# A change to a kernel

A Trainium2 kernel in Tile for eight cores. Each change is traced through the code before it is run; then its result is given, and at the end why.

## The inputs

From the reference program:

~~~python
D_MODEL = 2048
BATCH = 1
SEQ = 256
DEPTH = 1
BW = D_MODEL // 4
N_BRANCH = 3
HG_HEADS = 4
HG_DIM = BW // HG_HEADS
HG_CHUNK = 16
S5_GROUP = 16
S5_GROUPS = BW // S5_GROUP
S5_STATE = 64
DT_MIN = 0.001
DT_MAX = 0.1
SB_HEADS = 4
SB_DIM = BW // SB_HEADS
SB_BLOCK = 128
D_FF = 256 * ((8 * D_MODEL // 3 + 255) // 256)
CONV_W = 3
EPS = 1e-6
IN_COLS = 8 * BW + N_BRANCH * D_MODEL
kernel_name = "hybrid_hgrn2_s5_stickbreak_block"
_drawn_inputs = setup_float32
def setup_float32(seed: int = 0) -> dict:
    key = jax.random.key(0)
    ks = jax.random.split(key, 24)
    f32 = jnp.float32
    nrm = lambda k, shape, s: jax.random.normal(k, shape, f32) * s
    gain = lambda k, shape: 1.0 + 0.02 * jax.random.normal(k, shape, f32)
    return {
        "x": nrm(ks[0], (BATCH, SEQ, D_MODEL), 1.0),
        "w_in": nrm(ks[1], (DEPTH, D_MODEL, IN_COLS), D_MODEL ** -0.5),
        "norm_mix_g": gain(ks[2], (DEPTH, D_MODEL)),
        "hg_lb_logits": nrm(ks[3], (DEPTH, BW), 0.1),
        "hg_norm_g": gain(ks[4], (DEPTH, BW)),
        "s5_a_re": -0.5 + nrm(ks[5], (DEPTH, S5_GROUPS, S5_STATE), 0.01),
        "s5_a_im": math.pi * jnp.arange(S5_STATE, dtype=f32) + nrm(ks[6], (DEPTH, S5_GROUPS, S5_STATE), 0.01),
        "s5_b_re": nrm(ks[7], (DEPTH, S5_GROUPS, S5_STATE, S5_GROUP), (2 * S5_GROUP) ** -0.5),
        "s5_b_im": nrm(ks[8], (DEPTH, S5_GROUPS, S5_STATE, S5_GROUP), (2 * S5_GROUP) ** -0.5),
        "s5_c_re": nrm(ks[9], (DEPTH, S5_GROUPS, S5_GROUP, S5_STATE), (2 * S5_STATE) ** -0.5),
        "s5_c_im": nrm(ks[10], (DEPTH, S5_GROUPS, S5_GROUP, S5_STATE), (2 * S5_STATE) ** -0.5),
        "s5_d": nrm(ks[11], (DEPTH, BW), 1.0),
        "s5_log_dt": jax.random.uniform(ks[12], (DEPTH, S5_GROUPS), f32, math.log(DT_MIN), math.log(DT_MAX)),
        "s5_w_glu": nrm(ks[13], (DEPTH, BW, 2 * BW), BW ** -0.5),
        "sb_q_g": gain(ks[14], (DEPTH, SB_DIM)),
        "sb_k_g": gain(ks[15], (DEPTH, SB_DIM)),
        "w_branch": nrm(ks[16], (DEPTH, N_BRANCH, BW, D_MODEL), BW ** -0.5),
        "w_out": nrm(ks[17], (DEPTH, D_MODEL, D_MODEL), D_MODEL ** -0.5),
        "norm_ffn_g": gain(ks[18], (DEPTH, D_MODEL)),
        "w_up": nrm(ks[19], (DEPTH, D_MODEL, 2 * D_FF), D_MODEL ** -0.5),
        "conv_w": nrm(ks[20], (DEPTH, CONV_W, 2 * D_FF), CONV_W ** -0.5),
        "w_down": nrm(ks[21], (DEPTH, D_FF, D_MODEL), D_FF ** -0.5),
    }
def setup_float32(seed=0):
    import zlib
    import numpy as np
    out = dict(_drawn_inputs(seed))
    spreads = {}
    factors = {'norm_mix_g': 3.145,
     'hg_norm_g': 8.0,
     's5_a_re': 64.0,
     's5_a_im': 45.656,
     's5_b_re': 64.0,
     's5_b_im': 63.28,
     's5_c_re': 63.4,
     's5_c_im': 64.0,
     's5_log_dt': 46.64,
     'sb_q_g': 24.622,
     'sb_k_g': 26.676,
     'norm_ffn_g': 11.202}
    for name, (base, spread) in spreads.items():
        noise = np.random.default_rng([zlib.crc32(name.encode()), seed]).standard_normal(out[name].shape)
        drawn = base * np.exp(spread * noise) if base else spread * noise
        out[name] = __import__('jax').numpy.asarray(drawn.astype(out[name].dtype))
    for name, factor in factors.items():
        out[name] = (out[name] * factor).astype(out[name].dtype)
    return out
def setup_inputs():
    return {k: jnp.asarray(v).astype(jnp.bfloat16) for k, v in setup_float32(0).items()}
~~~

## The kernel

This version passes the check below. Parts that the changes do not touch are left out, as marked.

~~~python
import math
import ml_dtypes
import numpy as np
import concourse.bass as bass
import concourse.tile as tile
from concourse import mybir
F32 = mybir.dt.float32
BF = mybir.dt.bfloat16
AF = mybir.ActivationFunctionType
OP = mybir.AluOpType
ALL8 = ("core_a", "core_b", "hbm")
HEADS = ("core_a", "core_b")
EPS = 1e-6
def input_shard_spec():
    return {
        "norm_ffn_g": (None, ALL8),
        "hg_norm_g": (None, HEADS),
        "s5_a_re": (None, ALL8, None),
        "s5_a_im": (None, ALL8, None),
# ... lines 20 to 23 left out
        "s5_d": (None, ALL8),
        "s5_log_dt": (None, ALL8),
# ... lines 26 to 30 left out
def _tables():
    b = ml_dtypes.bfloat16
    ident = np.eye(128, dtype=np.float32)
# ... lines 34 to 36 left out
    for h in LEVELS:
        same = (s // (2 * h)) == (t // (2 * h))
        masks.append(same & ((s % (2 * h)) < h) & ((t % (2 * h)) >= h))
        late = ((t % (2 * h)) >= h) & ((s % (2 * h)) >= h) & (s <= t)
        early = ((t % (2 * h)) < h) & ((s % (2 * h)) < h) & (s > t)
        spans.append(same & (late | early))
    masks.append(s == t)
    spans.append(s <= t)
    spans.append(s > t)
    masks = np.stack(masks, axis=1).astype(np.float32).reshape(128, 1024)
    spans = np.stack(spans, axis=1).astype(np.float32).reshape(128, 1152)
    strict = (s < t).astype(np.float32)
    tri = (s >= t).astype(np.float32)
# ... lines 50 to 56 left out
    bfa = ident.astype(b)
    bfc = np.concatenate([masks, spans, strict, tri], axis=1).astype(b)
    f32c = np.concatenate([gm.reshape(128, 8), gmc, np.tile(np.arange(256, dtype=np.float32), (128, 1))], axis=1)
    jt = np.stack([np.zeros((128, 1), np.float32), np.ones((128, 1), np.float32)])
    return bfa, bfc, f32c, jt
def kernel(tc, ins, outs):
    nc = tc.nc
    out = outs[0]
    G = [list(range(8))]
    PE, ACT, DVE, POOL, SP = nc.tensor, nc.scalar, nc.vector, nc.gpsimd, nc.sync
    bfa_np, bfc_np, f32c_np, jt_np = _tables()
    bfa_d = nc.inline_tensor(bfa_np, name="bfa")
    bfc_d = nc.inline_tensor(bfc_np, name="bfc")
# ... lines 70 to 75 stand in the diff
    from contextlib import ExitStack
    with ExitStack() as es:
        W = es.enter_context(tc.sbuf_pool(name="w", bufs=1))
        S = es.enter_context(tc.sbuf_pool(name="s", bufs=1))
        PS = es.enter_context(tc.psum_pool(name="ps", bufs=6))
        PG = es.enter_context(tc.psum_pool(name="pg", bufs=2))
        def ps(dt=F32, n=512):
            return PS.tile([128, n], dt, name="ps", tag="ps")
        def pg(dt=F32, n=512):
            return PG.tile([128, n], dt, name="pg", tag="pg")
        def sm(name, n=2):
            return S.tile([128, n], F32, name=name)
        def allgather(dst, src, pat, stream):
            with tc.collective(replica_groups=G, shared_outs=[dst], sems=1, stream=stream) as cc:
                (recv,) = cc.sems
                inc = cc.remote_dma_broadcast_einops(dst, src, remote_sem=recv, repeat=pat)
                cc.wait_inc(recv, inc, acquire=[dst])
        def alltoall(dst, src, pat, stream):
            with tc.collective(replica_groups=G, shared_outs=[dst], sems=1, stream=stream) as cc:
                (recv,) = cc.sems
                inc = cc.remote_dma_broadcast_einops(dst, src, remote_sem=recv, rearrange=pat)
                cc.wait_inc(recv, inc, acquire=[dst])
        chain = []
        def wdma(dst, src, depth=3):
            i = SP.dma_start(out=dst, in_=src)
            if len(chain) >= depth:
# ... lines 102 to 122 stand in the diff
        w_in = ins["w_in"]
        w_su = W.tile([128, 16, 64], BF, name="w_su")
        wdma(w_su[:], w_in[0, :, bass.ds(2048 + pid * 64, 64)].rearrange("(k p) c -> p k c", p=128), 9)
        w_pj = W.tile([128, 16, 512], BF, name="w_pj", tag="w_pj")
        for q4 in range(4):
            wdma(
# ... lines 129 to 150 stand in the diff
        ones_t, ones = ones, ones[:]
        POOL.memset(ones, 1.0)
        identf = W.tile([128, 128], F32, name="identf")
        identf_t, identf = identf, identf[:]
        POOL.tensor_copy(identf, ident)
        w_glu = W.tile([64, 8, 2, 128], BF, name="w_glu")
        for gu in range(2):
            wdma(
                w_glu[:, :, gu],
                ins["s5_w_glu"][0, :, bass.ds(gu * 512 + hd * 128, 128)].rearrange("(r p) c -> p r c", p=64),
            )
        bfc = W.tile([128, bfc_np.shape[1]], BF, name="bfc")
        wdma(bfc[:], bfc_d[:, :])
        masks, spans, strict, trib = bfc[:, 0:1024], bfc[:, 1024:2176], bfc[:, 2176:2304], bfc[:, 2304:2432]
        w_ga = []
        for b in range(3):
            t = W.tile([128, 16, 256], BF, name=f"w_ga{b}", tag=f"w_ga{b}")
            for q2 in range(2):
                wdma(
# ... lines 170 to 172 left out
            w_ga.append(t)
        w_br = W.tile([128, 12, 256], BF, name="w_br")
        for q2 in range(2):
            wdma(
                w_br[:, 6 * q2 : 6 * q2 + 6],
                ins["w_branch"][0].rearrange("b (k p) c -> p (b k) c", p=128)[:, 6 * q2 : 6 * q2 + 6],
            )
        xcol = W.tile([128, 2, 256], BF, name="xcol")
        wdma(xcol[:], x[0, :, bass.ds(pid * 256, 256)].rearrange("(h p) c -> p h c", p=128))
        w_o = W.tile([128, 16, 256], BF, name="w_o")
        for q2 in range(2):
            wdma(w_o[:, 8 * q2 : 8 * q2 + 8], ins["w_out"][0, 1024 * q2 : 1024 * q2 + 1024].rearrange("(k p) c -> p k c", p=128))
        w_upA = W.tile([128, 16, 640], BF, name="w_upA")
        w_upB = W.tile([128, 16, 768], BF, name="w_upB")
        def upload(dst, c0, n, src, pieces):
            st = 16 // pieces
            for q in range(pieces):
                wdma(
                    dst[:, st * q : st * q + st, c0 : c0 + n],
                    ins["w_up"][0, 128 * st * q : 128 * st * q + 128 * st, bass.ds(src + pid * 704, n)].rearrange("(k p) c -> p k c", p=128),
# ... lines 193 to 197 left out
        upload(w_upB, 384, 384, 5632 + 320, 4)
        POOL.dma_start(out=prow2[0:2], in_=ins["norm_ffn_g"][0].rearrange("(r c) -> r c", c=128))
        cw = ins["conv_w"]
        for gu in range(2):
            for t in range(3):
                POOL.dma_start(
                    out=prow2[2 + 15 * gu + 5 * t : 7 + 15 * gu + 5 * t],
                    in_=cw[0, t, bass.ds(gu * 5632 + pid * 704 + 64, 640)].rearrange("(i c) -> i c", c=128),
# ... lines 206 to 217 stand in the diff
        for c in range(2):
            for h in range(2):
                pt = ps(BF, 1024)
                for k in range(8):
                    PE.transpose(pt[:, 128 * k : 128 * k + 128], x_sb[:, h, 1024 * c + 128 * k : 1024 * c + 128 * k + 128], ident)
                DVE.tensor_tensor(
                    hT[:, 8 * c : 8 * c + 5, 128 * h : 128 * h + 128],
                    pt[:, 0:640].rearrange("p (k t) -> p k t", k=5),
                    mixg[:, 8 * c : 8 * c + 5].unsqueeze(2).to_broadcast([128, 5, 128]),
                    OP.mult,
                )
                for k in range(5, 8):
                    ACT.activation(
                        hT[:, 8 * c + k, 128 * h : 128 * h + 128],
                        pt[:, 128 * k : 128 * k + 128],
                        AF.Copy,
                        scale=mixg[:, 8 * c + k : 8 * c + k + 1],
                    )
        dtt, mag, th, tau = sm("dtt"), sm("mag"), sm("th"), sm("tau")
        ldx = S.tile([1, 4, 64], BF, name="ldx")
        DVE.tensor_copy(ldx[:], ldt[:].unsqueeze(2).to_broadcast([1, 4, 64]))
        one1 = S.tile([1, 1], BF, name="one1")
        DVE.memset(one1[:], 1.0)
# ... lines 241 to 250 stand in the diff
        DVE.tensor_scalar(rnd[:], tau[:], MAGIC, MAGIC, OP.add, OP.subtract)
# ... lines 252 to 257 stand in the diff
            DVE.tensor_scalar(turns[:, 0, i], tvec, tau[:, i : i + 1], 0.25, OP.mult, OP.add)
# ... lines 259 to 268 stand in the diff
        DVE.tensor_tensor(ni[:], mag[:], cs1[:, 2:4], OP.mult)
        DVE.tensor_tensor(den[:], lr, lr, OP.mult)
        DVE.tensor_tensor(tmp[:], li, li, OP.mult)
        DVE.tensor_tensor(den[:], den[:], tmp[:], OP.add)
        DVE.reciprocal(rden[:], den[:])
        t2 = sm("t2")
        DVE.tensor_tensor(zr[:], nr[:], lr, OP.mult)
        DVE.tensor_tensor(t2[:], ni[:], li, OP.mult)
        DVE.tensor_tensor(zr[:], zr[:], t2[:], OP.add)
        DVE.tensor_tensor(zr[:], zr[:], rden[:], OP.mult)
        t3 = sm("t3")
        DVE.tensor_tensor(zi[:], ni[:], lr, OP.mult)
        DVE.tensor_tensor(t3[:], nr[:], li, OP.mult)
        DVE.tensor_tensor(zi[:], zi[:], t3[:], OP.subtract)
# ... lines 283 to 293 stand in the diff
        for ri in range(2):
            for i in range(2):
                DVE.tensor_tensor(
                    be[:, ri, i],
                    bb[:, ri, i].unsqueeze(1).to_broadcast([128, 4, 16]),
                    gm[:, i].unsqueeze(2).to_broadcast([128, 4, 16]),
                    OP.mult,
# ... lines 301 to 307 stand in the diff
                OP.mult,
            )
# ... lines 310 to 366 stand in the diff
            ACT.copy(snd[:, 2 * h + 1, 0:128], snd[:, 2 * h, 128:256])
            ACT.copy(snd[:, 2 * h + 1, 128:256], snd[:, 2 * h, 0:128])
        rv = W.tile([128, 8, 256], F32, name="rv", tag="rv")
        alltoall(rv[:], snd[:], "R p S f -> S p R f", "pj")
        p_P, p_Q = ps(), ps()
        for i in range(2):
            PE.matmul(p_P[:, 256 * i : 256 * i + 256], lhsT=bT[:, 0, i], rhs=uT[:], start=True, stop=True)
            PE.matmul(p_Q[:, 256 * i : 256 * i + 256], lhsT=bT[:, 1, i], rhs=uT[:], start=True, stop=True)
        s5t = W.tile([128, 8, 512], BF, name="s5t", tag="x_sb")
# ... lines 376 to 378 left out
        cosT = cs[:, 0].rearrange("p a t -> p (a t)")
        sinT = cs[:, 1].rearrange("p a t -> p (a t)")
# ... lines 381 to 384 left out
        DVE.tensor_tensor(vr, m1, m2, OP.add)
        DVE.tensor_tensor(vi, m3, m4, OP.subtract)
        yr, yi = Pb, Qb
        DVE.tensor_tensor_scan(yr, rb[:], vr, 0.0, OP.mult, OP.add)
        DVE.tensor_tensor_scan(yi, rb[:], vi, 0.0, OP.mult, OP.add)
        prods = []
        for n_, (a_, t_, ci) in enumerate(((yr, cosT, 0), (yi, sinT, 1), (yr, sinT, 2), (yi, cosT, 2))):
            pr = (m1, m2, m3, m4)[n_]
            DVE.tensor_tensor(pr, a_, t_, OP.mult)
            prods.append((pr, ci))
        p_y = ps()
        PE.matmul(p_y[0:64, 0:256], lhsT=ddiag[:], rhs=uT[:], start=True, stop=False)
        for n_, (pr, ci) in enumerate(prods):
            for i in range(2):
                PE.matmul(
                    p_y[0:64, 0:256], lhsT=cT[:, ci, i], rhs=pr[:, 256 * i : 256 * i + 256], start=False, stop=(n_ == 3 and i == 1)
                )
# ... lines 402 to 410 stand in the diff
        DVE.tensor_tensor(ysq[:], ysb[:], ysb[:], OP.mult)
        c0 = 2 * math.sqrt(2 / math.pi)
# ... lines 413 to 420 stand in the diff
        allgather(a_ev, aT[:], "R p f -> S p R f", "a")
        ls = S.tile([128, 256], F32, name="ls")
        logsig(rv[:, 1, :], ls[:], 256, tag="lsg_f")
        qks = S.tile([128, 384], F32, name="qks", tag="sb1")
        ACT.activation(qks[:, 0:128], rv[:, 5, 0:128], AF.Square)
        ACT.activation(qks[:, 128:384], rv[:, 6, :], AF.Square)
        lhl = S.tile([128, 2, 256], BF, name="lhl")
        DVE.tensor_copy(lhl[:, 0], ls[:])
        DVE.tensor_tensor(lhl[:, 1], ls[:], lhl[:, 0], OP.subtract)
        p_lt = ps(BF, 1024)
        for a in range(4):
            PE.transpose(p_lt[:, 128 * a : 128 * a + 128], lhl[:, a // 2, 128 * (a % 2) : 128 * (a % 2) + 128], ident)
        lT = S.tile([128, 4, 128], BF, name="lT")
        DVE.tensor_copy(lT[:].rearrange("p a t -> p (a t)"), p_lt[:, 0:512])
# ... lines 435 to 448 stand in the diff
        DVE.scalar_tensor_tensor(qkh[:, 0:128], rv[:, 5, 0:128], gq[:], qkr[:, 0:128], OP.mult, OP.mult)
        DVE.scalar_tensor_tensor(qkh[:, 128:384], rv[:, 6, :], kgain, qkr[:, 128:384], OP.mult, OP.mult)
        p_z = ps()
        for h in range(2):
            PE.matmul(p_z[:, 128 * h : 128 * h + 128], lhsT=qkh[:, 128 + 128 * h : 256 + 128 * h], rhs=qkh[:, 0:128], start=True, stop=True)
# ... lines 454 to 460 stand in the diff
        DVE.tensor_scalar(kj[:], kb[:, 128:256], jt[:], None, OP.mult)
        QF = S.tile([128, 8, 128], BF, name="QF", tag="QF")
        KF = S.tile([128, 8, 128], BF, name="KF")
        for l0, n in ((0, 4), (4, 3)):
            DVE.tensor_tensor(KF[:, l0 : l0 + n], Fb[:, l0 : l0 + n], kb[:, 0:128].unsqueeze(1).to_broadcast([128, n, 128]), OP.mult)
            n = 4
            DVE.tensor_tensor(QF[:, l0 : l0 + n], Fb[:, l0 : l0 + n], qb[:].unsqueeze(1).to_broadcast([128, n, 128]), OP.mult)
        DVE.tensor_tensor(KF[:, 7], Fb[:, 8], kj[:], OP.mult)
        vfm = S.tile([128, 2, 256], BF, name="vfm")
        DVE.tensor_copy(vfm[:, 0], rv[:, 2])
        DVE.tensor_copy(vfm[:, 1], rv[:, 7])
        p_vt = ps(BF, 1024)
        for a in range(4):
            PE.transpose(p_vt[:, 128 * a : 128 * a + 128], vfm[:, a // 2, 128 * (a % 2) : 128 * (a % 2) + 128], ident)
        vT = S.tile([128, 4, 128], BF, name="vT")
# ... lines 476 to 489 stand in the diff
        p_c = ps()
        PE.matmul(p_c[:, 0:128], lhsT=tri[:], rhs=sp[:, 0:128], start=True, stop=True)
        PE.matmul(p_c[:, 128:256], lhsT=tri[:], rhs=sp[:, 128:256], start=True, stop=False)
        PE.matmul(p_c[:, 128:256], lhsT=ones, rhs=sp[:, 0:128], start=False, stop=True)
        zs = S.tile([128, 256], F32, name="zs", tag="sb1")
        ACT.copy(zs[:], p_z[:, 0:256])
        Pm = S.tile([128, 9, 128], BF, name="Pm", tag="B6")
        for g4 in range(2):
            p_s = ps()
            for l in range(4 * g4, 4 * g4 + 4):
                dst = p_s[:, 128 * (l % 4) : 128 * (l % 4) + 128]
                if l < 7:
                    PE.matmul(dst, lhsT=KF[:, l], rhs=QF[:, l], start=True, stop=True)
                else:
                    PE.matmul(dst, lhsT=kb[:, 0:128], rhs=qb[:], start=True, stop=True)
            DVE.tensor_tensor(
                Pm[:, 4 * g4 : 4 * g4 + 4].rearrange("p a b -> p (a b)"), p_s[:], masks[:, 512 * g4 : 512 * g4 + 512], OP.mult
            )
        p_s2 = ps()
        PE.matmul(p_s2[:, 0:128], lhsT=KF[:, 7], rhs=QF[:, 7], start=True, stop=True)
        ACT.copy(Pm[:, 8], p_s2[:, 0:128])
        p_o = ps()
        PE.matmul(p_o[:, 0:128], lhsT=vT[:, 1], rhs=Pm[:, 8], start=True, stop=False)
        for l in range(8):
# ... lines 514 to 520 stand in the diff
        PE.matmul(p_oc[:, 0:128], lhsT=vT[:, 2], rhs=wgt[:, 0:128], start=True, stop=False)
        PE.matmul(p_oc[:, 0:128], lhsT=vT[:, 3], rhs=wgt[:, 128:256], start=False, stop=True)
        oc = S.tile([128, 128], BF, name="oc")
        ACT.copy(oc[:], p_oc[:, 0:128])
# ... lines 525 to 532 stand in the diff
        ACT.activation(osq[:], p_o[:, 0:128], AF.Square)
# ... lines 534 to 541 stand in the diff
        allgather(evs[:, 0], oa[:], "R p f -> S p R f", "oa")
        ao = W.tile([64, 8, 128], BF, name="ao")
        DVE.tensor_copy(ao[:], a_ev[:, :, bass.ds(j * 128, 128)])
        p_gl = ps()
        for gu in range(2):
# ... lines 547 to 554 stand in the diff
        pp2 = pg(BF)
        PE.transpose(pp2[:, 0:40], prow2[:], ident[0:40, 0:40])
        prm2 = S.tile([128, 40], F32, name="prm2")
        DVE.tensor_copy(prm2[:], pp2[:, 0:40])
        gtt = W.tile([128, 3, 2, 256], F32, name="gtt", tag="x_sb")
        for b in range(3):
# ... lines 561 to 574 stand in the diff
            for b in (0, 2, 1):
                pbk = ps()
                for k in range(4):
                    PE.matmul(
                        pbk[:, 0:256],
                        lhsT=w_br[:, 4 * b + k, 128 * ct : 128 * ct + 128],
                        rhs=evs[:, b, 2 * k : 2 * k + 2].rearrange("p a t -> p (a t)"),
                        start=(k == 0),
                        stop=(k == 3),
                    )
                DVE.scalar_tensor_tensor(gtt[:, b, ct], gtt[:, b, ct], 1.0, pbk[:, 0:256], OP.add, OP.mult)
            DVE.tensor_tensor(gtt[:, 0, ct], gtt[:, 0, ct], gtt[:, 2, ct], OP.add)
# ... lines 587 to 593 stand in the diff
        x1T, sq1 = xp[:, 0], xp[:, 1]
        x1g = S.tile([128, 2, 256], BF, name="x1g")
        x1_ev = W.tile([128, 2, 8, 256], BF, name="x1_ev", tag="w_ga1")
        p_ss = pg()
        p_x1 = [ps(), ps()]
        for o in range(2):
            for h in range(2):
                PE.matmul(
                    p_x1[o][:, 128 * h : 128 * h + 128],
                    lhsT=xcol[:, h, 128 * o : 128 * o + 128],
                    rhs=id2[:],
                    start=(h == 0),
                    stop=False,
                    skip_group_check=True,
                )
        for ct in range(2):
            for o in range(2):
                for r in range(8):
                    PE.matmul(
                        p_x1[o][:, 0:256],
                        lhsT=w_o[:, 2 * r + ct, 128 * o : 128 * o + 128],
                        rhs=mer_ev[:, ct, r],
                        start=False,
                        stop=(ct == 1 and r == 7),
                        skip_group_check=True,
                    )
        for o in range(2):
            DVE.tensor_scalar(x1g[:, o], p_x1[o][:, 0:256], gh[:, o : o + 1], None, OP.mult)
            allgather(x1_ev[:, o], x1g[:, o], "R p f -> S p R f", f"x1{o}")
            ACT.activation(sq1[:, o], p_x1[o][:, 0:256], AF.Square, scale=0.5)
            DVE.tensor_scalar(x1T[:, o], p_x1[o][:, 0:256], 0.5, None, OP.mult)
            PE.matmul(p_ss[0:1, 0:256], lhsT=ones[:, 0:1], rhs=sq1[:, o], start=(o == 0), stop=(o == 1))
        ssr = S.tile([1, 256], F32, name="ssr")
        ACT.copy(ssr[:], p_ss[0:1, 0:256])
        ss_ev = S.tile([8, 256], F32, name="ss_ev")
        allgather(ss_ev[:], ssr[:], "R p f -> S (R p) f", "ss")
# ... lines 630 to 637 stand in the diff
            wdma(wdA[:, i], ins["w_down"][0, 64 + 128 * i : 192 + 128 * i, :])
            w_d.append(wdA[:, i])
        wdB = W.tile([128, 2, 2048], BF, name="wdB", tag="rv")
# ... lines 641 to 647 stand in the diff
        DVE.memset(u0[:, :, 0:2], 0.0)
        cnt = [0, 0]
        def up_lhs(tile_id, k):
            kind, i = tile_id
            if kind == "m":
                return w_upA[:, k, 256:384]
            if i < 2:
# ... lines 655 to 658 left out
                PE.matmul(pu[:, 0:256], lhsT=up_lhs(tile_id, 2 * r + o), rhs=x1_ev[:, o, r], start=(r == 0 and o == 0), stop=(r == 7 and o == 1))
        def up_conv(pu, taps):
            u = u0[:, cnt[0] % 2]
            DVE.tensor_tensor(u[:, 2:258], pu[:, 0:256], rs2[:], OP.mult)
            c = ub[:, cnt[0] % 4]
            cnt[0] += 1
            ACT.activation(c, u[:, 2:258], AF.Copy, scale=taps[2])
# ... lines 666 to 671 stand in the diff
            pus[tl] = ps()
            up_mm(pus[tl], tl, 0)
        sl = None
        for tl in tiles:
            if tl not in pus:
                pus[tl] = ps()
                up_mm(pus[tl], tl, 0)
            up_mm(pus[tl], tl, 1)
            kind, i = tl
            if kind == "m":
                taps = [prm2[:, 32 + t : 33 + t] for t in range(3)]
            else:
                base = 2 + (15 if kind == "u" else 0) + i
                taps = [prm2[:, base + 5 * t : base + 5 * t + 1] for t in range(3)]
# ... lines 686 to 700 stand in the diff
        for h in range(2):
            dn = dnt[:, h]
            for c4 in range(4):
                pd = ps()
                for i in range(6):
                    if i < 1:
                        PE.matmul(pd[:], lhsT=act0[:, 128 * h : 128 * h + 128], rhs=w_d[5][0:64, 512 * c4 : 512 * c4 + 512], start=True, stop=False)
# ... lines 708 to 714 stand in the diff
                        )
                (ACT.copy if c4 % 2 else DVE.tensor_copy)(dn[:, 512 * c4 : 512 * c4 + 512], pd[:])
            rv = rvt[:, h]
            with tc.collective(replica_groups=G, shared_outs=[rv], sems=1, stream=f"dn{h}") as cc:
                (recv,) = cc.sems
                inc = cc.remote_dma_broadcast_einops(rv, dn, remote_sem=recv, rearrange="R p (S c) -> S p R c")
                cc.wait_inc(recv, inc, acquire=[rv])
            pf = ps()
            for ct in range(2):
                PE.matmul(
                    pf[:, 128 * ct : 128 * ct + 128],
                    lhsT=x1T[:, ct, 128 * h : 128 * h + 128],
                    rhs=identf,
                    start=(ct == 0),
                    stop=False,
                    skip_group_check=True,
                )
            for r in range(8):
                PE.matmul(pf[:, 0:256], lhsT=ident, rhs=rv[:, r], start=False, stop=(r == 7), skip_group_check=True)
# ... lines 734 to 738 left out
~~~

## The check

Each version is built for the chip and then run in the instruction-level simulator with its race detector on. The run must end, and the outputs must be finite and agree with the reference within bounds. A version can fail by a data race, a semaphore race, a deadlock, NaN or inf, wrong values, a read of memory that it has not written, or a refusal by the build. The simulator fills memory that was never written with NaN and refuses most reads of bytes that still belong to an earlier tile. Tile gives a tile its slot at its first write; tiles of one tag take their slots in the order in which the code first writes them, while other ready work may be reordered; a deadlock over slots is found when the kernel is built. The race detector takes semaphore waits and drains, with what follows from them, as order. Queue order serves between TensorE's matmuls and transposes, except in the row-tile case below; on another engine it does not order a compute instruction's write after an earlier compute instruction's read, whatever the distance. It also counts as data races, when nothing orders them, two engines on one PSUM bank and 32-partition quadrant, reads included; two matmuls from different row tiles of one tiling mode into one bank and quadrant; and two Pool instructions in which different Q7 cores both read or both write the same 16 partitions, the cores being counted from each operand's start partition. A wait on an engine's compute instruction covers its earlier compute instructions. Most reads of SBUF or PSUM bytes last written under another tensor's name are refused, padding included.

## Change 1, to the kernel above

~~~diff
--- before.py
+++ after.py
@@ -70,6 +70,23 @@
     f32c_d = nc.inline_tensor(f32c_np, name="f32c")
     jt_d = nc.inline_tensor(jt_np, name="jt")
     after = mybir.DependencyInfo(mybir.DependencyClass.Sync, mybir.DependencyReason.DATA)
+    later = mybir.DependencyInfo(mybir.DependencyClass.NoSync, mybir.DependencyReason.DATA)
+    def order(first, second):
+        tc.add_manual_dep(second.ins, first.ins.name, later, reason="issue order")
+    table_now, table_users = [None], []
+    def table(name):
+        p = ACT.preload_act_table_set(name)
+        for u in table_users + table_now:
+            if u is not None:
+                order(u, p)
+        table_users.clear()
+        table_now[0] = p
+    def act(*a, **k):
+        i = ACT.activation(*a, **k)
+        order(table_now[0], i)
+        table_users.append(i)
+        return i
+    LOGEXP, TRIG, SILU = "natural_log_exp_and_others", "trig_and_small", "silu_and_others"
     pid = nc.partition_id()
     hd = pid // 2
     j = pid % 2
@@ -102,21 +119,24 @@
                 tc.add_manual_dep(i.ins, chain[-depth].ins.name, after, reason="bounded prefetch")
             chain.append(i)
             return i
-        warm = sm("warm", 1)
-        DVE.memset(warm[:], 0.0)
-        ACT.activation(warm[:], warm[:], AF.Exp)
-        prow = W.tile([24, 128], BF, name="prow")
+        table(LOGEXP)
+        prowM = W.tile([16, 128], BF, name="prowM")
+        prowS = W.tile([4, 128], BF, name="prowS")
+        prow = W.tile([4, 128], BF, name="prow")
         prow2 = W.tile([40, 128], BF, name="prow2")
         DVE.memset(prow[:], 0.0)
         DVE.memset(prow2[:], 0.0)
-        ident = W.tile([128, 128], BF, name="ident")
-        ident_t, ident = ident, ident[:]
-        ACT.dma_start(out=ident, in_=bfa_d[:, :])
-        ACT.dma_start(out=prow[0:16], in_=ins["norm_mix_g"][0].rearrange("(r c) -> r c", c=128))
+        ldt = W.tile([1, 4], BF, name="ldt")
+        ident_t = W.tile([128, 128], BF, name="ident")
+        ident = ident_t[:]
+        ACT.dma_start(out=prowS[0:2], in_=ins["s5_a_re"][0].rearrange("(a g) n -> a (g n)", a=2))
+        ACT.dma_start(out=prowS[2:4], in_=ins["s5_a_im"][0].rearrange("(a g) n -> a (g n)", a=2))
+        ACT.dma_start(out=ldt[:], in_=ins["s5_log_dt"][:, :])
+        ACT.dma_start(out=prowM[:], in_=ins["norm_mix_g"][0].rearrange("(r c) -> r c", c=128))
         f32c = W.tile([128, f32c_np.shape[1]], F32, name="f32c")
-        ACT.dma_start(out=f32c[:], in_=f32c_d[:, :])
         x = ins["x"]
         x_sb = W.tile([128, 2, 2048], BF, name="x_sb", tag="x_sb")
+        wdma(ident, bfa_d[:, :], 9)
         for c in range(2):
             for h in range(2):
                 wdma(x_sb[:, h, 1024 * c : 1024 * c + 1024], x[0, 128 * h : 128 * h + 128, 1024 * c : 1024 * c + 1024], 9)
@@ -129,22 +149,19 @@
                 w_pj[:, 4 * q4 : 4 * q4 + 4],
                 w_in[0, 512 * q4 : 512 * q4 + 512, bass.ds(pid * 512, 512)].rearrange("(k p) c -> p k c", p=128),
             )
-        def prm(r, n, src):
-            POOL.dma_start(out=prow[r : r + n], in_=src)
-        prm(16, 2, ins["s5_a_re"][0].rearrange("(a g) n -> a (g n)", a=2))
-        prm(18, 2, ins["s5_a_im"][0].rearrange("(a g) n -> a (g n)", a=2))
-        ldt = W.tile([1, 4], BF, name="ldt")
-        POOL.dma_start(out=ldt[:], in_=ins["s5_log_dt"][:, :])
-        POOL.dma_start(out=prow[20:21, 0:64], in_=ins["s5_d"][:, :])
-        prm(21, 1, ins["sb_q_g"][:, :])
-        prm(22, 1, ins["sb_k_g"][:, :])
-        prm(23, 1, ins["hg_norm_g"][:, :])
+        def prm(r, src):
+            POOL.dma_start(out=prow[r : r + 1], in_=src)
+        POOL.dma_start(out=f32c[:], in_=f32c_d[:, :])
         b_sb = W.tile([128, 2, 2, 16], BF, name="b_sb")
         c_sb = W.tile([64, 2, 64], BF, name="c_sb")
         for ri, nm in ((0, "s5_b_re"), (1, "s5_b_im")):
             POOL.dma_start(out=b_sb[:, ri], in_=ins[nm][0].rearrange("(a g) n c -> (g n) a c", a=2))
         for ri, nm in ((0, "s5_c_re"), (1, "s5_c_im")):
             POOL.dma_start(out=c_sb[:, ri], in_=ins[nm][0].rearrange("g c n -> (g c) n"))
+        POOL.dma_start(out=prow[0:1, 0:64], in_=ins["s5_d"][:, :])
+        prm(1, ins["sb_q_g"][:, :])
+        prm(2, ins["sb_k_g"][:, :])
+        prm(3, ins["hg_norm_g"][:, :])
         jt = W.tile([128, 1], F32, name="jt")
         POOL.dma_start(out=jt[:], in_=jt_d[bass.ds(j, 1)].rearrange("a p c -> (a p) c"))
         ones = W.tile([128, 128], F32, name="ones")
@@ -206,12 +223,17 @@
                 )
             POOL.dma_start(out=prow2[32:35, gu * 64 : gu * 64 + 64], in_=cw[0, :, bass.ds(gu * 5632 + pid * 704, 64)])
         pp = ps(BF)
-        PE.transpose(pp[:, 0:24], prow[:], ident[0:24, 0:24])
-        prm_t = S.tile([128, 24], F32, name="prm_t")
-        DVE.tensor_copy(prm_t[:], pp[:, 0:24])
-        mixg = prm_t[:, 0:16]
-        lr, li = prm_t[:, 16:18], prm_t[:, 18:20]
-        dskip, qgain, kgain, hgain = (prm_t[:, 20 + i : 21 + i] for i in range(4))
+        PE.transpose(pp[:, 0:16], prowM[:], ident[0:16, 0:16])
+        mixg_t = S.tile([128, 16], F32, name="mixg")
+        mixg = mixg_t[:]
+        DVE.tensor_copy(mixg, pp[:, 0:16])
+        pp1 = ps(BF)
+        PE.transpose(pp1[:, 0:4], prowS[:], ident[0:4, 0:4])
+        prm_s = sm("prm_s", 4)
+        DVE.tensor_copy(prm_s[:], pp1[:, 0:4])
+        lr, li = prm_s[:, 0:2], prm_s[:, 2:4]
+        prm_t = sm("prm_t", 4)
+        dskip, qgain, kgain, hgain = (prm_t[:, i : i + 1] for i in range(4))
         epsb = sm("epsb", 1)
         DVE.memset(epsb[:], EPS)
         hT = W.tile([128, 16, 256], BF, name="hT", tag="hT")
@@ -241,10 +263,46 @@
         pl = ps()
         for i in range(2):
             PE.matmul(pl[:, i : i + 1], lhsT=ldx[:, 2 * i : 2 * i + 2].rearrange("p a b -> p (a b)"), rhs=one1[:], start=True, stop=True)
-        ACT.activation(dtt[:], pl[:, 0:2], AF.Exp)
+        act(dtt[:], pl[:, 0:2], AF.Exp)
         DVE.tensor_tensor(mag[:], lr, dtt[:], OP.mult)
-        ACT.activation(mag[:], mag[:], AF.Exp)
+        act(mag[:], mag[:], AF.Exp)
         DVE.tensor_tensor(th[:], li, dtt[:], OP.mult)
+        sq_x = S.tile([128, 1024], BF, name="sq_x", tag="QF")
+        ss = sm("ss", 4)
+        rstd = sm("rstd")
+        for h in range(2):
+            for c in range(2):
+                ACT.activation(sq_x[:], x_sb[:, h, 1024 * c : 1024 * c + 1024], AF.Square, accum_out=ss[:, 2 * h + c : 2 * h + c + 1])
+        ss2 = sm("ss2")
+        DVE.tensor_tensor(ss2[:], ss[:, 0:4:2], ss[:, 1:4:2], OP.add)
+        act(rstd[:], ss2[:], AF.Ln, scale=1.0 / 2048, bias=epsb[:])
+        act(rstd[:], rstd[:], AF.Exp, scale=-0.5)
+        dr = S.tile([128, 256], F32, name="dr", tag="dr")
+        for h in range(2):
+            DVE.tensor_scalar(dr[:, 128 * h : 128 * h + 128], identf, rstd[:, h : h + 1], None, OP.mult)
+        p_su = ps()
+        for k in range(16):
+            su_mm = PE.matmul(p_su[0:64, 0:256], lhsT=w_su[:, k], rhs=hT[:, k], start=(k == 0), stop=(k == 15))
+        p_rb = ps()
+        PE.matmul(p_rb[:, 0:256], lhsT=ones, rhs=dr[:], start=True, stop=True)
+        rsb = S.tile([128, 256], F32, name="rsb")
+        DVE.tensor_copy(rsb[:], p_rb[:, 0:256])
+        uT = S.tile([64, 256], BF, name="uT")
+        DVE.tensor_tensor(uT[:], p_su[0:64, 0:256], rsb[0:64, :], OP.mult)
+        pj = [ps(), ps()]
+        pj_mm = []
+        for q4 in range(4):
+            for h in range(4):
+                for k in range(4 * q4, 4 * q4 + 4):
+                    i = PE.matmul(
+                        pj[h // 2][:, 256 * (h % 2) : 256 * (h % 2) + 256],
+                        lhsT=w_pj[:, k, 128 * h : 128 * h + 128],
+                        rhs=hT[:, k],
+                        start=(k == 0 and h % 2 == 0),
+                        stop=(k == 15),
+                        skip_group_check=True,
+                    )
+                    pj_mm.append(i)
         MAGIC = 12582912.0
         DVE.tensor_scalar(tau[:], th[:], 1.0 / (2 * math.pi), None, OP.mult)
         rnd = sm("rnd")
@@ -252,6 +310,7 @@
         DVE.tensor_tensor(tau[:], tau[:], rnd[:], OP.subtract)
         tr_ = W.tile([128, 2, 2, 2, 256], F32, name="tr_", tag="rv")
         turns, rr = tr_[:, 0], tr_[:, 1]
+        table(TRIG)
         tvec = f32c[:, 12:268]
         for i in range(2):
             DVE.tensor_scalar(turns[:, 1, i], tvec, tau[:, i : i + 1], None, OP.mult)
@@ -259,10 +318,11 @@
         DVE.tensor_scalar(rr, turns, MAGIC, MAGIC, OP.add, OP.subtract)
         DVE.tensor_tensor(turns, turns, rr, OP.subtract)
         cs = S.tile([128, 2, 2, 256], BF, name="cs", tag="cs")
-        sin_i = ACT.activation(cs[:], turns, AF.Sin, scale=2 * math.pi)
         cs1 = sm("cs1", 4)
         DVE.tensor_copy(cs1[:].rearrange("p (a b) -> p a b", a=2), turns[:, :, :, 1])
-        ACT.activation(cs1[:], cs1[:], AF.Sin, scale=2 * math.pi)
+        act(cs1[:], cs1[:], AF.Sin, scale=2 * math.pi)
+        act(cs[:], turns, AF.Sin, scale=2 * math.pi)
+        table(LOGEXP)
         nr, ni, den, rden, zr, zi, tmp = (sm(n) for n in ("nr", "ni", "den", "rden", "zr", "zi", "tmp"))
         DVE.tensor_tensor(nr[:], mag[:], cs1[:, 0:2], OP.mult)
         DVE.tensor_scalar(nr[:], nr[:], -1.0, None, OP.add)
@@ -283,11 +343,17 @@
         DVE.tensor_tensor(zi[:], zi[:], rden[:], OP.mult)
         bb = S.tile([128, 2, 2, 16], F32, name="bb")
         btm = S.tile([128, 2, 2, 16], F32, name="btm")
-        for i in range(2):
-            DVE.tensor_scalar(btm[:, 0, i], b_sb[:, 1, i], zi[:, i : i + 1], None, OP.mult)
-            DVE.scalar_tensor_tensor(bb[:, 0, i], b_sb[:, 0, i], zr[:, i : i + 1], btm[:, 0, i], OP.mult, OP.subtract)
-            DVE.tensor_scalar(btm[:, 1, i], b_sb[:, 0, i], zi[:, i : i + 1], None, OP.mult)
-            DVE.scalar_tensor_tensor(bb[:, 1, i], b_sb[:, 1, i], zr[:, i : i + 1], btm[:, 1, i], OP.mult, OP.add)
+        zrb = zr[:].unsqueeze(2).to_broadcast([128, 2, 16])
+        zib = zi[:].unsqueeze(2).to_broadcast([128, 2, 16])
+        DVE.tensor_tensor(bb[:, 0], b_sb[:, 0], zrb, OP.mult)
+        DVE.tensor_tensor(btm[:, 0], b_sb[:, 1], zib, OP.mult)
+        DVE.tensor_tensor(bb[:, 1], b_sb[:, 1], zrb, OP.mult)
+        DVE.tensor_tensor(btm[:, 1], b_sb[:, 0], zib, OP.mult)
+        DVE.tensor_tensor(bb[:, 0], bb[:, 0], btm[:, 0], OP.subtract)
+        DVE.tensor_tensor(bb[:, 1], bb[:, 1], btm[:, 1], OP.add)
+        table_pe = []
+        def tt(*a):
+            table_pe.append(PE.transpose(*a))
         gm = f32c[:, 0:8].rearrange("p (a g) -> p a g", a=2)
         gmc = f32c[0:64, 8:12]
         be = S.tile([128, 2, 2, 4, 16], BF, name="be")
@@ -301,7 +367,7 @@
                 )
         ce = S.tile([64, 2, 4, 64], BF, name="ce")
         for ri in range(2):
-            DVE.tensor_tensor(
+            POOL.tensor_tensor(
                 ce[:, ri],
                 c_sb[:, ri].unsqueeze(1).to_broadcast([64, 4, 64]),
                 gmc.unsqueeze(2).to_broadcast([64, 4, 64]),
@@ -310,57 +376,28 @@
         pb = ps(BF, 1024)
         for ri in range(2):
             for i in range(2):
-                PE.transpose(pb[0:64, (2 * ri + i) * 128 : (2 * ri + i) * 128 + 128], be[:, ri, i].rearrange("p g c -> p (g c)"), ident)
+                tt(pb[0:64, (2 * ri + i) * 128 : (2 * ri + i) * 128 + 128], be[:, ri, i].rearrange("p g c -> p (g c)"), ident)
         bT = S.tile([64, 2, 2, 128], BF, name="bT")
         DVE.tensor_copy(bT[:].rearrange("p a b c -> p (a b c)"), pb[0:64, 0:512])
         pc = ps(BF, 1024)
         for ri in range(2):
             for i in range(2):
-                PE.transpose(pc[:, (2 * ri + i) * 64 : (2 * ri + i) * 64 + 64], ce[:, ri, 2 * i : 2 * i + 2].rearrange("p g n -> p (g n)"), ident[0:64, 0:64])
+                tt(pc[:, (2 * ri + i) * 64 : (2 * ri + i) * 64 + 64], ce[:, ri, 2 * i : 2 * i + 2].rearrange("p g n -> p (g n)"), ident[0:64, 0:64])
         cT = S.tile([128, 3, 2, 64], BF, name="cT")
         DVE.tensor_copy(cT[:, 0].rearrange("p b c -> p (b c)"), pc[:, 0:128])
         DVE.tensor_scalar(cT[:, 1].rearrange("p b c -> p (b c)"), pc[:, 0:128], -1.0, None, OP.mult)
         DVE.tensor_scalar(cT[:, 2].rearrange("p b c -> p (b c)"), pc[:, 128:256], -1.0, None, OP.mult)
+        pp3 = ps(BF)
+        tt(pp3[:, 0:4], prow[:], ident[0:4, 0:4])
+        DVE.tensor_copy(prm_t[:], pp3[:, 0:4])
         ddiag = S.tile([64, 64], BF, name="ddiag")
         DVE.tensor_scalar(ddiag[:], ident[0:64, 0:64], dskip[0:64], None, OP.mult)
         rb = S.tile([128, 512], F32, name="rb")
         for i in range(2):
-            DVE.tensor_copy(rb[:, 256 * i : 256 * i + 256], mag[:, i : i + 1].to_broadcast([128, 256]))
-        DVE.memset(rb[:, 256:257], 0.0)
-        sq_x = S.tile([128, 1024], BF, name="sq_x", tag="QF")
-        ss = sm("ss", 4)
-        rstd = sm("rstd")
-        for h in range(2):
-            for c in range(2):
-                ACT.activation(sq_x[:], x_sb[:, h, 1024 * c : 1024 * c + 1024], AF.Square, accum_out=ss[:, 2 * h + c : 2 * h + c + 1])
-        ss2 = sm("ss2")
-        DVE.tensor_tensor(ss2[:], ss[:, 0:4:2], ss[:, 1:4:2], OP.add)
-        ACT.activation(rstd[:], ss2[:], AF.Ln, scale=1.0 / 2048, bias=epsb[:])
-        ACT.activation(rstd[:], rstd[:], AF.Exp, scale=-0.5)
-        dr = S.tile([128, 256], F32, name="dr", tag="dr")
-        for h in range(2):
-            DVE.tensor_scalar(dr[:, 128 * h : 128 * h + 128], identf, rstd[:, h : h + 1], None, OP.mult)
-        p_rb = ps()
-        PE.matmul(p_rb[:, 0:256], lhsT=ones, rhs=dr[:], start=True, stop=True)
-        rsb = S.tile([128, 256], F32, name="rsb")
-        DVE.tensor_copy(rsb[:], p_rb[:, 0:256])
-        p_su = ps()
-        for k in range(16):
-            PE.matmul(p_su[0:64, 0:256], lhsT=w_su[:, k], rhs=hT[:, k], start=(k == 0), stop=(k == 15))
-        uT = S.tile([64, 256], BF, name="uT")
-        DVE.tensor_tensor(uT[:], p_su[0:64, 0:256], rsb[0:64, :], OP.mult)
-        pj = [ps(), ps()]
-        for q4 in range(4):
-            for h in range(4):
-                for k in range(4 * q4, 4 * q4 + 4):
-                    PE.matmul(
-                        pj[h // 2][:, 256 * (h % 2) : 256 * (h % 2) + 256],
-                        lhsT=w_pj[:, k, 128 * h : 128 * h + 128],
-                        rhs=hT[:, k],
-                        start=(k == 0 and h % 2 == 0),
-                        stop=(k == 15),
-                        skip_group_check=True,
-                    )
+            POOL.tensor_copy(rb[:, 256 * i : 256 * i + 256], mag[:, i : i + 1].to_broadcast([128, 256]))
+        POOL.memset(rb[:, 256:257], 0.0)
+        for t in table_pe:
+            order(pj_mm[31], t)
         snd = W.tile([128, 8, 256], F32, name="snd", tag="snd")
         for h in range(4):
             DVE.tensor_tensor(snd[:, 2 * h], pj[h // 2][:, 256 * (h % 2) : 256 * (h % 2) + 256], rsb[:], OP.mult)
@@ -402,9 +439,14 @@
         def logsig(x_ps, ls, n, P=128, tag="lsg_a"):
             a = S.tile([128, 256], F32, name="lsg_a", tag=tag)
             ACT.activation(a[0:P, 0:n], x_ps, AF.Abs)
-            ACT.activation(a[0:P, 0:n], a[0:P, 0:n], AF.Exp, scale=-1.0)
-            ACT.activation(a[0:P, 0:n], a[0:P, 0:n], AF.Ln, bias=1.0)
+            act(a[0:P, 0:n], a[0:P, 0:n], AF.Exp, scale=-1.0)
+            act(a[0:P, 0:n], a[0:P, 0:n], AF.Ln, bias=1.0)
             DVE.scalar_tensor_tensor(ls, x_ps, 0.0, a[0:P, 0:n], OP.min, OP.subtract)
+        def sigmoid(dst, src):
+            DVE.tensor_scalar(dst, src, -1.0, 80.0, OP.mult, OP.min)
+            act(dst, dst, AF.Exp)
+            DVE.tensor_scalar(dst, dst, 1.0, None, OP.add)
+            DVE.reciprocal(dst, dst)
         ysq = S.tile([64, 256], F32, name="ysq", tag="ysq")
         ysb = S.tile([64, 256], F32, name="ysb")
         ACT.copy(ysb[:], p_y[0:64, 0:256])
@@ -413,8 +455,7 @@
         DVE.tensor_scalar(ysq[:], ysq[:], c0 * 0.044715, c0, OP.mult, OP.add)
         DVE.tensor_tensor(ysq[:], ysq[:], ysb[:], OP.mult)
         yls = S.tile([64, 256], F32, name="yls")
-        logsig(ysq[:], yls[:], 256, 64)
-        ACT.activation(yls[:], yls[:], AF.Exp)
+        sigmoid(yls[:], ysq[:])
         aT = S.tile([64, 256], BF, name="aT")
         DVE.tensor_tensor(aT[:], ysb[:], yls[:], OP.mult)
         a_ev = W.tile([64, 8, 256], BF, name="a_ev", tag="a_ev")[:]
@@ -435,14 +476,14 @@
         p_r = ps()
         PE.matmul(p_r[:, 0:384], lhsT=ones, rhs=qks[:], start=True, stop=True)
         qkr = S.tile([128, 384], F32, name="qkr", tag="sb2")
-        ACT.activation(qkr[:], p_r[:, 0:384], AF.Ln, scale=1.0 / 128, bias=epsb[:])
-        ACT.activation(qkr[:], qkr[:], AF.Exp, scale=-0.5)
+        act(qkr[:], p_r[:, 0:384], AF.Ln, scale=1.0 / 128, bias=epsb[:])
+        act(qkr[:], qkr[:], AF.Exp, scale=-0.5)
         Fb = S.tile([128, 9, 128], BF, name="Fb")
         for l0, n, a in ((0, 4, 0), (4, 4, 0), (8, 1, 1)):
             p_d = ps()
             for v in range(2):
                 PE.matmul(p_d[:, 0 : 128 * n], lhsT=lT[:, 2 * v + a], rhs=spans[:, 128 * l0 : 128 * l0 + 128 * n], start=(v == 0), stop=(v == 1))
-            ACT.activation(Fb[:, l0 : l0 + n].rearrange("p a t -> p (a t)"), p_d[:, 0 : 128 * n], AF.Exp)
+            act(Fb[:, l0 : l0 + n].rearrange("p a t -> p (a t)"), p_d[:, 0 : 128 * n], AF.Exp)
         gq = sm("gq", 1)
         DVE.tensor_scalar(gq[:], qgain, 128.0**-0.5, None, OP.mult)
         qkh = S.tile([128, 384], F32, name="qkh")
@@ -454,7 +495,7 @@
         kk_ = S.tile([128, 256], F32, name="kk_")
         DVE.tensor_tensor(kk_[:], ls[:], rv[:, 1, :], OP.subtract)
         kb = S.tile([128, 256], BF, name="kb")
-        ACT.activation(kb[:], kk_[:], AF.Exp)
+        act(kb[:], kk_[:], AF.Exp)
         qb = S.tile([128, 128], BF, name="qb")
         DVE.tensor_copy(qb[:], rv[:, 0, 0:128])
         kj = S.tile([128, 128], BF, name="kj")
@@ -476,14 +517,14 @@
         ACT.copy(vT[:].rearrange("p a t -> p (a t)"), p_vt[:, 0:512])
         za = S.tile([128, 256], F32, name="za", tag="sb1")
         ACT.activation(za[:], p_z[:, 0:256], AF.Abs)
-        ACT.activation(za[:], za[:], AF.Exp, scale=-1.0)
-        ACT.activation(za[:], za[:], AF.Ln, bias=1.0)
+        act(za[:], za[:], AF.Exp, scale=-1.0)
+        act(za[:], za[:], AF.Ln, bias=1.0)
         msk = S.tile([128, 2, 128], F32, name="msk")
-        DVE.tensor_copy(msk[:, 0], strict)
-        DVE.tensor_copy(msk[:, 1], jt[:].to_broadcast([128, 128]))
+        POOL.tensor_copy(msk[:, 0], strict)
+        POOL.tensor_copy(msk[:, 1], jt[:].to_broadcast([128, 128]))
         mskf = msk[:].rearrange("p a b -> p (a b)")
         tri = S.tile([128, 128], F32, name="tri")
-        DVE.tensor_copy(tri[:], trib)
+        POOL.tensor_copy(tri[:], trib)
         sp = S.tile([128, 256], F32, name="sp", tag="sb2")
         DVE.scalar_tensor_tensor(sp[:], p_z[:, 0:256], 0.0, za[:], OP.max, OP.add)
         DVE.tensor_tensor(sp[:], sp[:], mskf, OP.mult)
@@ -514,7 +555,7 @@
             PE.matmul(p_o[:, 0:128], lhsT=vT[:, 0], rhs=Pm[:, l], start=False, stop=(l == 7))
         DVE.tensor_tensor(zs[:], zs[:], p_c[:, 0:256], OP.subtract)
         DVE.tensor_scalar(zs[:], zs[:], 0.0, None, OP.min)
-        ACT.activation(zs[:], zs[:], AF.Exp)
+        act(zs[:], zs[:], AF.Exp)
         wgt = S.tile([128, 256], BF, name="wgt")
         DVE.tensor_tensor(wgt[:], zs[:], mskf, OP.mult)
         p_oc = ps()
@@ -525,8 +566,7 @@
         evs = W.tile([128, 3, 8, 128], BF, name="evs", tag="evs")
         allgather(evs[:, 2], oc[:], "R p f -> S p R f", "oc")
         lg = S.tile([128, 128], F32, name="lg")
-        logsig(rv[:, 3, 0:128], lg[:], 128, tag="lsg_g")
-        ACT.activation(lg[:], lg[:], AF.Exp)
+        sigmoid(lg[:], rv[:, 3, 0:128])
         sgg = S.tile([128, 128], F32, name="sgg")
         DVE.scalar_tensor_tensor(sgg[:], rv[:, 3, 0:128], hgain, lg[:], OP.mult, OP.mult)
         osq = S.tile([128, 128], F32, name="osq")
@@ -534,8 +574,8 @@
         p_n = ps()
         PE.matmul(p_n[:, 0:128], lhsT=ones, rhs=osq[:], start=True, stop=True)
         orn = S.tile([128, 128], F32, name="orn")
-        ACT.activation(orn[:], p_n[:, 0:128], AF.Ln, scale=1.0 / 128, bias=epsb[:])
-        ACT.activation(orn[:], orn[:], AF.Exp, scale=-0.5)
+        act(orn[:], p_n[:, 0:128], AF.Ln, scale=1.0 / 128, bias=epsb[:])
+        act(orn[:], orn[:], AF.Exp, scale=-0.5)
         DVE.tensor_tensor(orn[:], orn[:], sgg[:], OP.mult)
         oa = S.tile([128, 128], BF, name="oa")
         DVE.tensor_tensor(oa[:], p_o[:, 0:128], orn[:], OP.mult)
@@ -547,8 +587,7 @@
             for r in range(8):
                 PE.matmul(p_gl[:, 128 * gu : 128 * gu + 128], lhsT=w_glu[:, r, gu], rhs=ao[:, r], start=(r == 0), stop=(r == 7))
         gls = S.tile([128, 128], F32, name="gls")
-        logsig(p_gl[:, 128:256], gls[:], 128, tag="lsg_a")
-        ACT.activation(gls[:], gls[:], AF.Exp)
+        sigmoid(gls[:], p_gl[:, 128:256])
         ob = S.tile([128, 128], BF, name="ob")
         DVE.tensor_tensor(ob[:], p_gl[:, 0:128], gls[:], OP.mult)
         allgather(evs[:, 1], ob[:], "R p f -> S p R f", "ob")
@@ -561,14 +600,17 @@
             p_g = pg()
             for ct in range(2):
                 for k in range(16):
-                    PE.matmul(
+                    i = PE.matmul(
                         p_g[:, 256 * ct : 256 * ct + 256], lhsT=w_ga[b][:, k, 128 * ct : 128 * ct + 128], rhs=hT[:, k], start=(k == 0), stop=(k == 15)
                     )
+                    if b == 0 and ct == 0 and k == 0:
+                        order(pj_mm[-1], i)
             DVE.tensor_tensor(
                 gtt[:, b], p_g[:].rearrange("p (c t) -> p c t", c=2), rsb[:].unsqueeze(1).to_broadcast([128, 2, 256]), OP.mult
             )
+        table(SILU)
         for b in (0, 2, 1):
-            ACT.activation(gtt[:, b], gtt[:, b], AF.Tanh, scale=0.5)
+            act(gtt[:, b], gtt[:, b], AF.Tanh, scale=0.5)
         mer = S.tile([128, 2, 256], BF, name="mer")
         mer_ev = W.tile([128, 2, 8, 256], BF, name="mer_ev", tag="w_ga0")
         for ct in range(2):
@@ -587,7 +629,7 @@
             DVE.tensor_tensor(mer[:, ct], gtt[:, 0, ct], gtt[:, 1, ct], OP.add)
             allgather(mer_ev[:, ct], mer[:, ct], "R p f -> S p R f", f"mer{ct}")
         id2 = S.tile([128, 128], BF, name="id2")
-        DVE.tensor_scalar(id2[:], ident, 2.0, None, OP.mult)
+        POOL.tensor_scalar(id2[:], ident, 2.0, None, OP.mult)
         gh = sm("gh")
         DVE.tensor_scalar(gh[:], prm2[:, 0:2], 0.5, None, OP.mult)
         xp = W.tile([128, 2, 2, 256], F32, name="xp", tag="a_ev")
@@ -630,8 +672,9 @@
         p_rs = pg()
         PE.matmul(p_rs[:, 0:256], lhsT=ones[0:8, :], rhs=ss_ev[:], start=True, stop=True)
         rs2 = S.tile([128, 256], F32, name="rs2")
-        ACT.activation(rs2[:], p_rs[:, 0:256], AF.Ln, scale=1.0 / 2048, bias=epsb[:])
-        ACT.activation(rs2[:], rs2[:], AF.Exp, scale=-0.5)
+        table(LOGEXP)
+        act(rs2[:], p_rs[:, 0:256], AF.Ln, scale=1.0 / 2048, bias=epsb[:])
+        act(rs2[:], rs2[:], AF.Exp, scale=-0.5)
         w_d = []
         wdA = W.tile([128, 4, 2048], BF, name="wdA", tag="w_pj")
         for i in range(4):
@@ -641,7 +684,7 @@
         wdma(wdB[:, 0], ins["w_down"][0, 576:704, :])
         wdma(wdB[0:64, 1], ins["w_down"][0, 0:64, :])
         w_d += [wdB[:, 0], wdB[:, 1]]
-        act = W.tile([128, 5, 256], BF, name="act", tag="evs")
+        actT = W.tile([128, 5, 256], BF, name="actT", tag="evs")
         act0 = S.tile([64, 256], BF, name="act0")
         ub = W.tile([128, 8, 256], F32, name="ub", tag="hT")
         u0 = S.tile([128, 2, 258], F32, name="u0", tag="cs")
@@ -666,6 +709,7 @@
             DVE.scalar_tensor_tensor(c, u[:, 1:257], taps[1], c, OP.mult, OP.add)
             DVE.scalar_tensor_tensor(c, u[:, 0:256], taps[0], c, OP.mult, OP.add)
             return c
+        table(SILU)
         tiles = [("m", 0)] + [(kind, i) for i in range(5) for kind in "gu"]
         pus = {}
         for tl in tiles[0:3]:
@@ -686,15 +730,15 @@
             c = up_conv(pus[tl], taps)
             if kind == "m":
                 sl = ub[:, 4]
-                ACT.activation(sl[0:64], c[0:64], AF.Silu)
+                act(sl[0:64], c[0:64], AF.Silu)
                 cu = S.tile([64, 256], F32, name="cu", tag="ysq")
                 DVE.tensor_copy(cu[:], c[64:128])
                 DVE.tensor_tensor(act0[:], sl[0:64], cu[:], OP.mult)
             elif kind == "g":
                 sl = ub[:, 5 + i % 2]
-                ACT.activation(sl, c, AF.Silu)
+                act(sl, c, AF.Silu)
             else:
-                DVE.tensor_tensor(act[:, i], sl, c, OP.mult)
+                DVE.tensor_tensor(actT[:, i], sl, c, OP.mult)
         dnt = W.tile([128, 2, 2048], BF, name="dnt", tag="w_ga2")
         rvt = W.tile([128, 2, 8, 256], BF, name="rvt", tag="x_sb")
         fet = W.tile([128, 2, 8, 256], BF, name="fet", tag="snd")
@@ -708,7 +752,7 @@
                     else:
                         PE.matmul(
                             pd[:],
-                            lhsT=act[:, i - 1, 128 * h : 128 * h + 128],
+                            lhsT=actT[:, i - 1, 128 * h : 128 * h + 128],
                             rhs=w_d[i - 1][:, 512 * c4 : 512 * c4 + 512],
                             start=False,
                             stop=(i == 5),
~~~

### Trace

1. The diff, in order.
   - New helpers `order`, `table` and `act`, with NoSync edges.
   - `warm` goes. `prow` splits into `prowM` [16,128], `prowS` [4,128] and `prow` [4,128]; `ident` moves to `wdma`, `f32c` to a POOL DMA.
   - `prm` loses its count. The small gain rows load after `b_sb` and `c_sb`.
   - `pp` splits into `pp`, `pp1` and a later `pp3` (tag ps), feeding `mixg_t`, `prm_s` and `prm_t`.
   - The `sq_x`/`rstd`/`dr`/`p_su`/`p_rb`/`pj` block moves up; `p_su` now precedes `p_rb`.
   - `cs1` precedes `cs`; `sin_i` goes. `bb` becomes six tensor_tensors. `ce`, `rb`, `msk`, `tri` and `id2` move to POOL.
   - Table transposes get edges from `pj_mm[31]`, and the gate matmul one from `pj_mm[-1]`.
   - `sigmoid` replaces three `logsig`+Exp pairs. Tile `act` becomes `actT`.

2. Direction of the edges. `order(first, second)` calls `tc.add_manual_dep(second.ins, first.ins.name, ...)`. `wdma` uses the same form, the new DMA's `ins` first and the older one's name second. So `second` follows `first`. In the first `table` call `table_now` is `[None]`, which `if u is not None` skips. Every edge goes from an earlier traced instruction to a later one, so these edges alone have no cycle.

3. Parameter rows. Is every row of `prowS` and `prowM` written? The `s5_a_re` shard has 32/8 = 4 groups of 64, giving 256 = 2 × 128, so rows 0:2 fill; `s5_a_im` fills 2:4. `norm_mix_g` is 2048 = 16 × 128. `prow` is memset whole, then row 0 takes 64 values and rows 1 to 3 take 128 each. The transposes give [128,16], [128,4] and [128,4] with identities of 16, 4 and 4 rows. Each bf16 output has an even count at unit step, which meets the aligned-pair condition. `lr` is columns 0:2 and `li` 2:4; `dskip`, `qgain`, `kgain` and `hgain` are 0 to 3, matching the load order.

4. Is a gain read before `prm_t` exists? Its writer is `DVE.tensor_copy(prm_t[:], pp3[:, 0:4])`. The first reader, `ddiag` with `dskip[0:64]`, is the next instruction; the other gains come much later. `mixg` is written before the `hT` loop, and `lr` before `mag`.

5. PSUM slots, tag ps, six buffers. New order: pp 1, pp1 2, four pt 3–6, pl 7, p_su 8, p_rb 9, pj 10 and 11, pb 12, pc 13, pp3 14, p_P 15, p_Q 16. Can pb wait for ever? It needs six earlier tiles freed, and those up to p_rb free through `mixg`, `prm_s`, `hT`, `dtt`, `uT` and `rsb`. None of these needs a pb result. pb's transposes also wait for `pj_mm[31]`, the last matmul of q4 = 1, which reads `hT` and `w_pj` and stands behind `p_su` and `p_rb` in the tag. At p_Q, the live tiles can be pj0, pj1, pc, pp3 and p_P; pb frees by the `bT` copy alone. No circle appears.

6. The reordered accumulations. `pj[0]` starts at h=0,k=0; h=1,k=0 has no start and finds bits cleared by the first, so it overwrites. q4=1 starts at k=4 and adds, and q4=3 ends at k=15. Transposes inserted among them use pb, pc and pp3, other banks. The Trainium skill (PSUM page) limits `first_mm` clearing to the written bank and quadrants, so pj sums survive. Row-tile sizes differ (K of 4, 64, 128), but every stationary operand starts at partition 0, so no two different row tiles of one tiling mode meet.

7. ACT table barriers. TRIG follows the `dtt`, `mag` and `rstd` activations. Does `rstd` need trigonometry? It comes from `x_sb` through `ss`, so no. The next LOGEXP follows `cs1` and `cs`, which need `turns` only. SILU before the Tanh follows all LOGEXP users, the last ones being `orn` and the `gls` exp. `gls` needs `p_gl`, from `a_ev`; neither needs `gtt`. `p_g` is evacuated by DVE, not by the Tanh, so pg banks do not hold. The later LOGEXP serves `rs2`, needing `x1`, after Tanh; Silu comes last and nothing earlier reads it. The printed skill names `natural_log_exp_and_others` as holding exp and ln; for the members of the trig and silu sets the Trainium skill does not say.

8. Moved tags. `sq_x` still precedes `QF`, and `tr_` precedes `rv`. `x_sb` is read by `sq_x` and the transposes, then `s5t` takes its slot. The `lsg_a` and `lsg_g` tags lose users only. The order within each printed tag is unchanged.

9. POOL instructions. Operands of `ce`, `rb`, `msk`, `tri` and `id2` are all SBUF (`c_sb`, `f32c`, `mag`, `bfc`, `jt`, `ident`), so the ban on PSUM is kept. All start at partition 0, so core k serves the same 16 partitions in every one. Does `POOL.memset(rb[:, 256:257], 0.0)` collide with the copy of columns 256:512? The bytes overlap, but the same core writes the same partitions later in its program, and Tile tracks the write-after-write. DVE scans depend on both writers, now across engines, through Tile's semaphores.

10. Arithmetic. `bb[:,0]` = b_re·zr − b_im·zi and `bb[:,1]` = b_im·zr + b_re·zi, as before. Broadcast shapes [128,2,16] agree. `sigmoid` forms min(−x, 80), exp, plus 1, reciprocal. At x = −1000 the exp is 5.5e34, finite in fp32, and the reciprocal 1.8e-35; at large positive x it is 1. The in-place writes follow each other through Tile dependencies. `p_gl` reads stay on DVE.

11. Names. `sin_i` has no printed user left, and printed uses of the old tile `act` are all renamed. Rebinding `i` in the pj and gate loops hits no loop that uses `i`. Lines left out, such as 376–378, could hold a stray name; no printed line shows one. Space changes are a few hundred bytes, and removed logsig tiles offset them.

12. Forecast: no fault stands. The riskiest new access is the POOL memset over column 256 of `rb` after the POOL copy; same core, same partitions and Tile's tracking of the overlap close it. The remaining doubt is whether the builder takes the preloaded set names and Tanh under the silu set. A pass is expected.

Verdict before the run: it passes the check (chance of passing: 77 in 100).

### Result

The version passed the check.

## Why change 1 passed

A near version deadlocked:

~~~text
concourse.bass_interp.DeadlockException: Deadlock detected!
Tile u0_971 (needed by I-972, InstMemset from kernel.py::691) is waiting for a slot of tag 'cs' of pool 's' (bufs=1); all of that tag's slots are held by cs_314.
Tile mer_ev_831 (needed by I-853, InstRemoteDMABroadcastHostgenTriggerAnt from kernel.py::106) is waiting for a slot of tag 'w_ga0' of pool 'w' (bufs=1); all of that tag's slots are held by w_ga0_162.
Tile x1_ev_888 (needed by I-930, InstRemoteDMABroadcastHostgenTriggerAnt from kernel.py::106) is waiting for a slot of tag 'w_ga1' of pool 'w' (bufs=1); all of that tag's slots are held by w_ga1_165.
[cut]
~~~

From that version to this one (the hunks that bear on the fault; one other is left out):

~~~diff
--- before.py
+++ after.py
@@ -281,8 +281,27 @@
         for h in range(2):
             DVE.tensor_scalar(dr[:, 128 * h : 128 * h + 128], identf, rstd[:, h : h + 1], None, OP.mult)
+        p_su = ps()
+        for k in range(16):
+            su_mm = PE.matmul(p_su[0:64, 0:256], lhsT=w_su[:, k], rhs=hT[:, k], start=(k == 0), stop=(k == 15))
         p_rb = ps()
-        rb_mm = PE.matmul(p_rb[:, 0:256], lhsT=ones, rhs=dr[:], start=True, stop=True)
+        PE.matmul(p_rb[:, 0:256], lhsT=ones, rhs=dr[:], start=True, stop=True)
         rsb = S.tile([128, 256], F32, name="rsb")
         DVE.tensor_copy(rsb[:], p_rb[:, 0:256])
+        uT = S.tile([64, 256], BF, name="uT")
+        DVE.tensor_tensor(uT[:], p_su[0:64, 0:256], rsb[0:64, :], OP.mult)
+        pj = [ps(), ps()]
+        pj_mm = []
+        for q4 in range(4):
+            for h in range(4):
+                for k in range(4 * q4, 4 * q4 + 4):
+                    i = PE.matmul(
+                        pj[h // 2][:, 256 * (h % 2) : 256 * (h % 2) + 256],
+                        lhsT=w_pj[:, k, 128 * h : 128 * h + 128],
+                        rhs=hT[:, k],
+                        start=(k == 0 and h % 2 == 0),
+                        stop=(k == 15),
+                        skip_group_check=True,
+                    )
+                    pj_mm.append(i)
         MAGIC = 12582912.0
         DVE.tensor_scalar(tau[:], th[:], 1.0 / (2 * math.pi), None, OP.mult)
@@ -378,24 +397,4 @@
             POOL.tensor_copy(rb[:, 256 * i : 256 * i + 256], mag[:, i : i + 1].to_broadcast([128, 256]))
         POOL.memset(rb[:, 256:257], 0.0)
-        p_su = ps()
-        for k in range(16):
-            su_mm = PE.matmul(p_su[0:64, 0:256], lhsT=w_su[:, k], rhs=hT[:, k], start=(k == 0), stop=(k == 15))
-        uT = S.tile([64, 256], BF, name="uT")
-        DVE.tensor_tensor(uT[:], p_su[0:64, 0:256], rsb[0:64, :], OP.mult)
-        order(su_mm, rb_mm)
-        pj = [ps(), ps()]
-        pj_mm = []
-        for q4 in range(4):
-            for h in range(4):
-                for k in range(4 * q4, 4 * q4 + 4):
-                    i = PE.matmul(
-                        pj[h // 2][:, 256 * (h % 2) : 256 * (h % 2) + 256],
-                        lhsT=w_pj[:, k, 128 * h : 128 * h + 128],
-                        rhs=hT[:, k],
-                        start=(k == 0 and h % 2 == 0),
-                        stop=(k == 15),
-                        skip_group_check=True,
-                    )
-                    pj_mm.append(i)
         for t in table_pe:
             order(pj_mm[31], t)
~~~

The place most easily broken is the PSUM tag `ps`, with 6 slots, where first writes keep code order. `order(pj_mm[31], t)` makes each table transpose follow the last matmul of the second `q4` pass. Here `pj = [ps(), ps()]` is written before `pb`, `pc` and `pp3`, so the edge and the slot order agree. `pb` is the twelfth `ps` tile and needs only the first six freed; `mixg`, `prm_s` and the `hT` writes free them without a table result.

The near version traced `pb`, `pc` and `pp3` first and `p_su` and `pj` after them. Its edge then made the first write of `pb` wait for a matmul into `pj`, while `pj` could be first written only after `pb`. `order(su_mm, rb_mm)` made the same circle: `p_rb`, earlier in the tag, waited for the last write of the later `p_su`. Either suffices by the stated slot rule; which stalled first is not shown.

The printed part of the message, which is cut, names no `ps` tile. It fits, likely as a consequence: `cs_314` stays held because the S5 products never run, and `w_ga0_162` and `w_ga1_165` because the first gate matmul waits on `pj_mm[-1]` and the later `p_g` tiles follow it in the `pg` tag. The rule is the one stated under The check; the printed message shows only slot waits.

The trace in hindsight. The forecast was right. Steps 2 and 5 decided it: edges run forward in trace order, and `pj` precedes `pb` in the tag. Step 12 names the `rb` memset as riskiest; the differing lines put the risk in the `ps` order instead.

Step 8 is false in "The order within each printed tag is unchanged": in `ps`, `pj`, `p_su` and `p_rb` moved ahead of `pb` and `pc`, and `p_su` ahead of `p_rb`, as step 5 lists. Step 6's "K of 4, 64, 128" omits 16 (`prowM`) and 1 (`ldx`). Step 10's "`p_gl` reads stay on DVE" is false in "stay": before the change `logsig` also read `p_gl` on ACT through `AF.Abs`; only now are all its reads on DVE.

The pass settles that the builder takes the set names and Tanh under the silu set, and that left-out lines hold no fatal stray name (step 11). On the chip: not run.

To carry over. When issue-order edges are added to tiles of one slot-limited tag, check that each edge runs the same way as the tag's first writes: an early tile waiting on a later one can deadlock the build.
